# A change to a kernel

A Trainium2 kernel in raw Bass. Each change is traced through the code before it is run; then its result is given, and at the end why.

## The inputs

From the reference program:

~~~python
D_MODEL = 1024
BATCH = 1
SEQ = 1024
DEPTH = 1
DEC_BATCH = 8
DEC_SEQ = 4
PAST_LEN = 2048
PAGE_SIZE = 128
RWKV_HEAD_DIM = 64
RWKV_HEADS = D_MODEL // RWKV_HEAD_DIM
RWKV_WIDTH = RWKV_HEADS * RWKV_HEAD_DIM
DECAY_LORA = 64
AAA_LORA = 64
GATE_LORA = 128
LNX_EPS = 64e-5
RWKV_COLS = 3 * RWKV_WIDTH + DECAY_LORA + AAA_LORA + GATE_LORA
ATTN_HEAD_DIM = 64
HEADS_PER_GROUP = 4
WINDOWS = (128, 512, 2048)
DILATIONS = (1, 4, 16)
N_GROUPS = len(WINDOWS)
ATTN_WIDTH = N_GROUPS * HEADS_PER_GROUP * ATTN_HEAD_DIM
ATTN_OUT_WIDTH = HEADS_PER_GROUP * ATTN_HEAD_DIM
ATTN_SCALE = ATTN_HEAD_DIM ** -0.5
BLOCK = 128
NEG = -1e30
D_FF = 4 * D_MODEL
PLE_DIM = 256
NORM_EPS = 1e-6
IN_COLS = RWKV_COLS + 3 * ATTN_WIDTH + 2 * D_MODEL
kernel_name = "rwkv7_dilated_swa_hybrid_step"
~~~

The reference program's inputs, by name, type and shape:

~~~text
x_prompt: float32 [1, 1024, 1024]
x_sample: float32 [8, 4, 1024]
cache_kv_g0: float32 [1, 8, 128, 2, 4, 64]
cache_kv_g1: float32 [1, 8, 512, 2, 4, 64]
cache_kv_g2: float32 [1, 8, 2048, 2, 4, 64]
state_wkv: float32 [1, 8, 16, 64, 64]
state_shift: float32 [1, 8, 3328]
p_prompt: float32 [1, 1, 1024, 256]
p_sample: float32 [1, 8, 4, 256]
norm_mix: float32 [1, 1024]
w_in: float32 [1, 1024, 7680]
shift_mu: float32 [1, 3328]
decay_w0: float32 [1, 1024]
decay_w2: float32 [1, 64, 1024]
aaa_a0: float32 [1, 1024]
aaa_a2: float32 [1, 64, 1024]
gate_g2: float32 [1, 128, 1024]
k_k: float32 [1, 1024]
k_a: float32 [1, 1024]
r_k: float32 [1, 16, 64]
lnx_w: float32 [1, 1024]
lnx_b: float32 [1, 1024]
w_branch_rwkv: float32 [1, 1024, 1024]
w_branch_attn: float32 [1, 256, 1024]
w_out: float32 [1, 1024, 1024]
norm_mlp: float32 [1, 1024]
w_ff1: float32 [1, 1024, 4096]
w_ff2: float32 [1, 4096, 1024]
norm_ple: float32 [1, 1024]
w_ple: float32 [1, 256, 1024]
w_ple_gate: float32 [1, 1024, 1024]
norm_final: float32 [1024]
~~~

## The kernel

This version passes the check below. Parts that the changes do not touch are left out, as marked.

~~~python
import concourse.bass as bass
from concourse import mybir
from contextlib import ExitStack
F32 = mybir.dt.float32
F32R = mybir.dt.float32r
ACT = mybir.ActivationFunctionType
ALU = mybir.AluOpType
AXX = mybir.AxisListType.X
P = 128
D = 1024
KT = D // P
SEQ = 1024
DB, DS = 8, 4
NS = DB * DS
T = SEQ + NS
# ... lines 16 to 20 left out
GROUPS, HPG = 3, 4
DIL = (1, 4, 16)
STEP = (1, 4, 8)
AW = HPG * HD
BL = 128
NB = SEQ // BL
C = 64
QC = 4
QUADS = SEQ // (C * QC)
QT = QC * C
# ... lines 31 to 35 left out
LEVELS = 6
# ... lines 37 to 52 left out
    out, at = {}, 0
# ... lines 54 to 57 left out
CST, NCST = _columns([("ident", P), ("ident2", HD), ("ones", P), ("ones2", P), ("gram", P), ("gram_s", P), ("level", LEVELS * HD),
# ... lines 59 to 64 left out
class Blocks:
    def __init__(self, banks):
        self.banks = banks
    def __getitem__(self, at):
        rows, c, cols = at
        if isinstance(c, slice):
            return self.banks[rows, :, :]
        return self.banks[rows, c // 2, C * (c % 2):C * (c % 2) + C][:, cols]
class Steps:
    def __init__(self, sem, names, ahead=1):
        self.sem, self.names, self.at, self.ahead, self.first = sem, list(names), 0, ahead, 0
# ... lines 76 to 78 left out
    def done(self, name, ins):
        assert self.names[self.at % len(self.names)] == name, (name, self.names[self.at % len(self.names)])
        self.at += 1
        ins.then_inc(self.sem, 1)
    def wait(self, eng, name, turn):
        eng.wait_ge(self.sem, turn * len(self.names) + ((self.first + self.ahead) * len(self.names) + self.names.index(name) + 1))
# ... lines 85 to 112 left out
class RmsNorm:
    def __init__(self, nc, name, x, gain, cst, out, psum, ctx, top, low=None):
        sb = lambda n, *s: ctx.enter_context(nc.sbuf_tensor(f"{name}_{n}", [P, *s], F32))
        sem = lambda n: top.enter_context(nc.semaphore(f"{name}_{n}"))
        self.nc, self.x, self.gain, self.cst, self.out, self.low, self.psum = nc, x, gain, cst, out, low, psum
# ... lines 118 to 145 left out
    def scalar_high(self, act):
        for k in range(KT):
            act.wait_ge(self.normed, k + 1)
            self.nc.scalar.activation(self.out[:, k, :], self.full[:, k % 2, :], ACT.Copy).then_inc(self.high_done, 1)
# ... lines 150 to 162 left out
def rms_norm(nc, name, x, gain, cst, out, psum, top, store=None, arrive=None):
# ... lines 164 to 193 left out
def attention_projection(nc, top, g, hT, wa, wb, wa_in, wb_in, tables_in, psum, qT, kT, vtok, vnew, k_out, v_out, prefetch):
    with ExitStack() as ctx:
        sem = lambda n: top.enter_context(nc.semaphore(f"{n}{g}"))
        full, evac, v_full, v_evac, stored = (sem(n) for n in ("qk_full", "qk_evac", "v_full", "v_evac", "kv_stored"))
        with nc.Block() as block:
# ... lines 199 to 233 left out
            def _(act):
                for i in range(4):
                    act.wait_ge(full, i + 1)
                    dst = (qT if i < 2 else kT)[:, i % 2, :]
                    nc.scalar.activation(thirds(dst), psum[:, 3 * (i % 2):3 * (i % 2) + 3, 0:TT], ACT.Copy, scale=HD ** -0.5 if i < 2 else 1.0).then_inc(evac, 1)
# ... lines 239 to 244 left out
def prompt_counts(nc, top):
    sem = lambda n: top.enter_context(nc.semaphore(f"att_{n}"))
    names = {"pool": ["q0", "q1"], "score": ["scores"], "pe": ["pt", "pv"], "vec": ["mask", "max"], "out": ["o"], "act": ["e0", "e1", "e2", "e3", "pt"]}
    return [Steps(sem(n), names[n], ahead=2) for n in names], sem("zero"), [sem(f"stored{s}") for s in range(2)]
def attention_prompt(nc, top, g, counts, psum, qT, kT, vtok, att, ident, scratch, prefetch):
    with ExitStack() as ctx:
        sb = lambda n, *s: ctx.enter_context(nc.sbuf_tensor(f"{n}{g}", [P, *s], F32))
# ... lines 252 to 259 left out
        def turns(eng, unit):
            def run(t, half_t, parity):
                first = half_t if g == 1 else t
                both = {0: not (isinstance(t, int) and t == 0), 1: parity == 1, 2: False}[g]
                unit(t, first, both, parity, half_t)
            if g == 0:
                run(0, 0, 0)
                with eng.Fori(0, NB // 2 - 1) as i:
                    run(2 * i + 1, i, 1)
                    run(2 * i + 2, i + 1, 0)
                run(NB - 1, NB // 2 - 1, 1)
            else:
                with eng.Fori(0, NB // 2) as i:
                    run(2 * i, i, 0)
                    run(2 * i + 1, i, 1)
# ... lines 275 to 296 left out
        with nc.Block() as block:
# ... lines 298 to 355 left out
            def _(vec):
# ... lines 357 to 370 left out
                def values(t, f, both, s, k):
                    pe_s.wait(vec, "pv", t)
                    out_s.done("o", nc.vector.tensor_copy(stage[:, s, 0:AW], O))
# ... lines 374 to 405 left out
def sample_scores(nc, top, g, psum, qT, kT, att, K, k_in, scores):
    tt = 1 if g == 0 else DS
    with ExitStack() as ctx:
        Q = ctx.enter_context(nc.sbuf_tensor(f"sq{g}", [P, 2, NS, 32], F32))
        sem = lambda n: top.enter_context(nc.semaphore(f"samp_{n}{g}"))
        k_new, q_up, full, done = (sem(n) for n in ("k_new", "q_up", "full", "done"))
        with nc.Block() as block:
# ... lines 413 to 418 left out
            def _(vec):
                place = att("place").rearrange("p (a t c) -> p a t c", a=2, t=NS)
                for hp in range(2):
                    nc.vector.tensor_tensor(Q[:, hp, :, :], qT[:, hp, SEQ:T][:, :, None].to_broadcast([P, NS, 32]), place[:, hp, :, :], ALU.mult).then_inc(q_up, 1)
                vec.wait_ge(full, 1)
                nc.vector.tensor_tensor(scores[:, g, :], psum[:, 0, 0:SK], att("fresh")[:, g * SK:(g + 1) * SK], ALU.add).then_inc(done, 1)
# ... lines 425 to 435 left out
def sample_attention(nc, top, ctx, psum, att, ident, scores, vnew, V, v_in, v2_in, attn):
    sb = lambda n, s: ctx.enter_context(nc.sbuf_tensor(n, s, F32))
# ... lines 438 to 441 left out
    sem = lambda n: top.enter_context(nc.semaphore(f"sa_{n}"))
    chain, exped, turned, copied, summed, placed = (sem(n) for n in ("chain", "exped", "turned", "copied", "summed", "placed"))
    flat = scores[:, :, :].rearrange("p g k -> p (g k)")
    def vector(vec):
# ... lines 446 to 451 left out
        for g in range(GROUPS):
            nc.vector.tensor_tensor(pn[:, g, :, :], scores[:, g, NCACHE:SK][:, None, :].to_broadcast([P, DB, DS]), att("own8")[:, :, None].to_broadcast([P, DB, DS]), ALU.mult).then_inc(chain, 1)
        vec.wait_ge(turned, 1)
# ... lines 455 to 459 left out
    def placing(act):
        act.wait_ge(summed, 1)
        for hp in range(2):
            for h in range(2):
                rows = slice(h * HD, (h + 1) * HD)
                src = psum[rows, 2 + hp, 0:P].rearrange("p (n h) -> p h n", h=HPG)[:, 2 * hp + h, :]
                nc.scalar.activation(attn[rows, hp, SEQ:T], src, ACT.Copy).then_inc(placed, 1)
    def tensor(pe):
# ... lines 468 to 471 left out
        last.then_inc(turned, 1)
# ... lines 473 to 494 left out
def attention_ends(nc, top, psum, ident, scratch, attn, prefetch, samples):
    with ExitStack() as ctx:
        sb = lambda n, *s: ctx.enter_context(nc.sbuf_tensor(n, [P, NB, *s], F32))
        rows = sb("cg_rows", GROUPS, STG)
        w, wd, nmin, den = sb("cg_w", GROUPS, HPG), sb("cg_wd", GROUPS, HPG), sb("cg_min", HPG), sb("cg_den", HPG)
        sem = lambda n: top.enter_context(nc.semaphore(f"cg_{n}"))
        loaded, chain, exped, summed, turned, placed = (sem(n) for n in ("loaded", "chain", "exped", "summed", "turned", "placed"))
        sample_vector, sample_scalar, sample_placing, sample_tensor, sample_last = samples(ctx)
        with nc.Block() as block:
# ... lines 504 to 509 left out
            def _(vec):
# ... lines 511 to 517 left out
                nc.vector.tensor_tensor(w[:, :, :, :], nmin[:, :, None, :].to_broadcast([P, NB, GROUPS, HPG]), nm, ALU.subtract).then_inc(chain, 1)
# ... lines 519 to 521 left out
                nc.vector.tensor_reduce(den[:, :, :], wd[:, :, :, :].rearrange("p n g h -> p n h g"), AXX, ALU.add).then_inc(chain, 1)
# ... lines 523 to 525 left out
                nc.vector.tensor_tensor(w[:, :, :, :], w[:, :, :, :], den[:, :, None, :].to_broadcast([P, NB, GROUPS, HPG]), ALU.mult).then_inc(chain, 1)
                vec.wait_ge(chain, 7)
                for n in range(NB):
                    vals = rows[:, n, :, 0:AW].rearrange("p g (h e) -> p g h e", h=HPG)
                    nc.vector.tensor_tensor(vals, vals, w[:, n, :, :][:, :, :, None].to_broadcast([P, GROUPS, HPG, HD]), ALU.mult).then_inc(chain, 1)
                    vec.wait_ge(chain, 8 + 2 * n)
                    nc.vector.tensor_tensor(rows[:, n, 0, 0:AW], rows[:, n, 0, 0:AW], rows[:, n, 1, 0:AW], ALU.add).then_inc(chain, 1)
                    vec.wait_ge(chain, 9 + 2 * n)
                    nc.vector.tensor_tensor(rows[:, n, 0, 0:AW], rows[:, n, 0, 0:AW], rows[:, n, 2, 0:AW], ALU.add).then_inc(summed, 1)
            @block.scalar
            def _(act):
# ... lines 537 to 539 left out
                for n in range(NB):
                    act.wait_ge(turned, n + 1)
                    nc.scalar.activation(attn[:, :, n * BL:(n + 1) * BL], psum[:, 4 + n % 2, 0:2 * BL].rearrange("p (a t) -> p a t", a=2), ACT.Copy).then_inc(placed, 1)
                sample_placing(act)
            @block.tensor
            def _(pe):
                sample_tensor(pe)
                for n in range(NB):
# ... lines 548 to 552 left out
                    last.then_inc(turned, 1)
                sample_last(pe)
def rwkv_lora_inputs(nc, top, hT, w_lora, shift0, vec_sb, mu1, cst, psum, low, shift_sb):
    with ExitStack() as ctx:
        sb = lambda n, s: ctx.enter_context(nc.sbuf_tensor(n, s, F32))
# ... lines 558 to 560 left out
        sem = lambda n: top.enter_context(nc.semaphore(n))
        loaded, full, evac, lerp, kept, zero, done = (sem(f"lora_{n}") for n in ("loaded", "full", "evac", "lerp", "kept", "zero", "done"))
        with nc.Block() as block:
# ... lines 564 to 572 left out
            def _(act):
                for i in range(2):
                    acc = psum[:, 3 * i:3 * i + 3, 0:TT]
                    act.wait_ge(full, i + 1)
                    nc.scalar.activation(thirds(raw[:, i, 1:1 + T]), acc, ACT.Copy).then_inc(evac, 1)
                    nc.scalar.activation(thirds(part[:, i, :]), acc, ACT.Copy, scale=mu1[:, 24 + i:25 + i]).then_inc(evac, 1)
# ... lines 579 to 583 left out
            def _(pool):
                for i in range(2):
                    pool.wait_ge(evac, 2 * i + 1)
                    nc.gpsimd.tensor_copy(shift_sb[:, 24 + i, 0:1], raw[:, i, SEQ:SEQ + 1]).then_inc(kept, 1)
                    nc.gpsimd.tensor_copy(shift_sb[:, 24 + i, 1:9], raw[:, i, SEQ + DS:1 + T:DS]).then_inc(kept, 1)
            @block.vector
            def _(vec):
                nc.vector.memset(raw[:, :, 0:1], 0.0).then_inc(zero, 1)
                vec.wait_ge(zero, 1)
                for i in range(2):
                    mu = vec_sb[:, VEC["shift_mu"] + 24 + i:VEC["shift_mu"] + 25 + i]
                    vec.wait_ge(evac, 2 * i + 2)
                    nc.vector.scalar_tensor_tensor(low[:, i, :], raw[:, i, 0:T], mu, part[:, i, :], ALU.mult, ALU.add).then_inc(lerp, 1)
                    vec.wait_ge(lerp, 2 * i + 1)
                    nc.vector.scalar_tensor_tensor(low[:, i, SEQ:T:DS], shift0[:, 24 + i, :], mu, part[:, i, SEQ:T:DS], ALU.mult, ALU.add).then_inc(lerp, 1)
class Turns:
    def __init__(self, sem, names):
        self.sem, self.names, self.at = sem, list(names), 0
        assert len(set(self.names)) == len(self.names)
    def done(self, name, ins):
        assert self.names[self.at % len(self.names)] == name, (name, self.names[self.at % len(self.names)])
        self.at += 1
        ins.then_inc(self.sem, 1)
    def wait(self, eng, name, turn):
        if turn >= 0:
            eng.wait_ge(self.sem, turn * len(self.names) + self.names.index(name) + 1)
def rwkv_pairs(nc, top, hT, w_pair, shift0, s0T, vec_sb, mu1, ka1, cst, psum, low, shift_sb, out, wkv_p, wkv_s):
    with ExitStack() as ctx:
        sb = lambda n, *s: ctx.enter_context(nc.sbuf_tensor(n, [P, *s], F32))
# ... lines 613 to 623 left out
        LT = sb("LT", QC, C)
# ... lines 625 to 629 left out
        Gs, X, XT, SP = sb("Gs", QC, C), sb("X", QC, C), sb("XT", QC, C), sb("SP", C)
# ... lines 631 to 634 left out
        ident, ident2 = cst("ident"), cst("ident2")
        ones2, gram, gram_s, reset = cst("ones2"), cst("gram"), cst("gram_s"), cst("reset")
        level = cst("level").rearrange("p (l c) -> p l c", l=LEVELS)
        tok8 = cst("tok8")
        half = (slice(0, HD), slice(HD, P))
        feat = (slice(0, C), slice(C, P))
        bank = lambda i: psum[:, i, :]
        G = [bank(0).rearrange("p (c t) -> p c t", c=QC), bank(1).rearrange("p (c t) -> p c t", c=QC)]
        TK = bank(0).rearrange("p (c h t) -> p c h t", c=QC, h=2)
        VT = bank(1)[:, 0:QT].rearrange("p (c t) -> p c t", c=QC)
# ... lines 645 to 651 stand in the diff
        samp_straight, samp_inv, samp_inv_t = (bank(2)[:, P + i * C:P + (i + 1) * C].rearrange("p (c t) -> p c t", c=1) for i in range(3))
        samp_TK, samp_VT = bank(2)[:, 0:P].rearrange("p (h t) -> p h t", h=2), bank(2)[:, P:P + C]
        samp_RH, samp_UU = (bank(2)[:, P + i * C:P + (i + 1) * C].rearrange("p (c t) -> p c t", c=1) for i in (1, 2))
        samp_S = bank(2).rearrange("p (b v) -> p b v", b=DB)
        def blocks(tile):
            return tile.rearrange("p (b t) -> p b t", b=DB)
        def turns(name, names):
            return Turns(top.enter_context(nc.semaphore(name)), names)
        sem = lambda n: top.enter_context(nc.semaphore(n))
        zero = sem("rwkv_zero")
        w3_in, lw_in, gw_in = [sem(f"rkv_w_in{z}") for z in range(3)], sem("lora2_w_in"), sem("gate_w_in")
        s0_in, own_in = sem("s0_in"), sem("s0_own_in")
        sp_out, ss_out = (sem(f"wkv_{n}_out") for n in ("prompt", "sample"))
        pe_n = turns("pe_next", ["k", "r", "v"])
        act_n = turns("act_next", ["k", "r", "v"])
        pe_p = turns("pe_prep", ["decay", "aaa", "ksum", "bonus"])
        act_p = turns("act_prep", ["part_k", "part_r", "sig_w", "part_v", "sig_a", "ksq", "t1", "ln", "rn", "pp", "pr", "pi"])
        vec_p = turns("vec_prep", ["lerp_k", "cum", "lerp_r", "nmax", "lerp_v", "rkk", "kkn", "bon"])
# ... lines 670 to 686 stand in the diff
        act_s = turns("act_samp", ["kb", "sv0", "sv1", "v0", "v1", "u1"])
        pool_s = turns("pool_samp", ["b", "k", "kx"])
        pe_o = turns("pe_post", ["centre", "var", "gate"])
        vec_o = turns("vec_post", ["yn", "yb", "out"])
        act_o = turns("act_post", ["cen", "sq", "ln", "rs"])
        where = lambda u: divmod(u, QUADS)
        width = lambda u: WU if u % QUADS == QUADS - 1 else QT
        cols = lambda u: slice(u % QUADS * QT, u % QUADS * QT + width(u))
        wide = lambda tile, u: tile[:, 0:width(u)]
        tail = slice(QT, WU)
        def col(name, j):
            return vec_sb[:, VEC[name] + j:VEC[name] + j + 1]
        def chunks(tile):
            return tile[:, 0:QT].rearrange("p (c t) -> p c t", c=QC)
        def valid(u):
            return 0 <= u < UNITS
        with nc.Block() as block:
            @block.sync
            def _(sp):
# ... lines 706 to 712 left out
                for j in range(PAIRS):
# ... lines 714 to 727 left out
                    vec_q.wait(sp, f"s1{QC - 1}", j * QUADS + QUADS - 1)
# ... lines 729 to 735 left out
            def _(pool):
# ... lines 737 to 747 left out
                def keys(u):
# ... lines 749 to 751 left out
                    pe_q.wait(pool, "tk", u - 1)
# ... lines 753 to 757 left out
                    pool_v.done("before", nc.gpsimd.tensor_tensor(wide(pp[b], v), wide(cs[b], v), wide(sg[b], v), ALU.subtract))
# ... lines 759 to 767 left out
                def sample_keys(u):
                    j, b = u // QUADS, u % 3
                    pe_s.wait(pool, "tk", j - 1)
                    pool_s.done("b", nc.gpsimd.tensor_tensor(samp_BK[:, 0, 0:3:2, 0:NS], av[b][:, None, tail].to_broadcast([P, 2, NS]), cs[b][:, None, tail].to_broadcast([P, 2, NS]), ALU.mult))
                    pool_s.done("k", nc.gpsimd.tensor_tensor(samp_BK[:, 0, 1, 0:NS], km[b][:, tail], cs[b][:, tail], ALU.mult))
                def sample_blocks(j):
                    act_s.wait(pool, "kb", j)
# ... lines 775 to 798 left out
            def _(act):
# ... lines 800 to 807 left out
                def part_keys(v):
# ... lines 809 to 811 left out
                    if valid(v - 3) and (v - 3) % QUADS == QUADS - 1:
                        pool_s.wait(act, "k", (v - 3) // QUADS)
                        vec_s.wait(act, "a1", (v - 3) // QUADS)
                        pe_s.wait(act, "vt", (v - 3) // QUADS)
# ... lines 816 to 819 left out
                def part_values(v):
                    pe_q.wait(act, "vt", v - 3)
# ... lines 822 to 848 left out
                def centres(p):
                    pe_o.wait(act, "centre", p)
                    vec_o.wait(act, "yb", p - 1)
                    act_o.done("cen", nc.scalar.activation(wide(centred, p), wide(mid, p), ACT.Copy))
                    act_o.done("sq", nc.scalar.activation(wide(rinv, p), wide(mid, p), ACT.Square, scale=HD ** -0.5))
                def var_log(p):
                    pe_o.wait(act, "var", p)
                    act_o.done("ln", nc.scalar.activation(wide(rinv, p), wide(side, p), ACT.Ln, bias=cst("lnx_eps")))
                def var_root(p):
                    act_o.wait(act, "ln", p)
                    act_o.done("rs", nc.scalar.activation(wide(rinv, p), wide(rinv, p), ACT.Exp, scale=-0.5))
# ... lines 860 to 865 stand in the diff
                        o = half[1 - h]
                        act_q.done(f"v{h}", nc.scalar.activation(SU[o, :, :, h, :], VT[o, :, None, :].to_broadcast([HD, QC, 2, HD]), ACT.Copy))
                def chain(u, c):
                    if c:
                        vec_q.wait(act, f"s1{c - 1}", u)
                    else:
                        vec_q.wait(act, f"s1{QC - 1}", u - 1)
                        vec_z.wait(act, "z1", u // QUADS)
                        vec_h.wait(act, "pc", u)
                    for h in range(2):
                        act_q.done(f"sp{h}{c}", nc.scalar.activation(SP[half[h], :], SV[half[h], c, h, :], ACT.Copy, scale=PC[half[h], u % 2, c:c + 1]))
                    pe_q.wait(act, f"u{c}", u)
                    act_q.done(f"u1_{c}", nc.scalar.activation(UV[HD:P, c, 1, :], UU[HD:P, c, :], ACT.Copy))
                def sample_values(j):
                    pe_s.wait(act, "vt", j)
                    pool_s.wait(act, "kx", j - 1)
                    act_s.done("kb", nc.scalar.activation(samp_KB[:, :, :], samp_TK, ACT.Copy))
                    for h in range(2):
                        o = half[1 - h]
                        act_s.done(f"sv{h}", nc.scalar.activation(SVs[o, h, :, :], samp_VT[o, None, :].to_broadcast([HD, DB, HD]), ACT.Copy))
                    for h in range(2):
                        o = half[1 - h]
                        act_s.done(f"v{h}", nc.scalar.activation(samp_UV[o, h, :], samp_VT[o, :], ACT.Copy))
                def sample_update(j):
                    pe_s.wait(act, "u", j)
                    act_s.done("u1", nc.scalar.activation(samp_UV[HD:P, 1, :], samp_UU[HD:P, 0, :], ACT.Copy))
                def unit(u):
                    v, p, j = u + 2, u - 1, u // QUADS
                    last = u % QUADS == QUADS - 1
                    if valid(v):
                        part_keys(v)
# ... lines 897 to 916 stand in the diff
                    chain(u, 0)
                    if last:
                        sample_values(j)
                    if valid(u + 3):
                        evacuate(u + 3, "r")
                    if valid(v):
                        decay_before(v)
# ... lines 924 to 932 left out
                    pe_q.wait(act, f"y{QC - 1}", u)
# ... lines 934 to 961 left out
            def _(vec):
# ... lines 963 to 965 left out
                nc.vector.scalar_tensor_tensor(centre[:, :], ones2, -1.0 / HD, ident, ALU.mult, ALU.add).then_inc(zero, 1)
                vec.wait_ge(zero, ZEROED - 1)
                nc.vector.tensor_copy(samp_XT[:, 0, NS:C], ident2[:, NS:C]).then_inc(zero, 1)
                vec.wait_ge(zero, ZEROED)
                def mask_lower(n, h):
                    pe_g.wait(vec, f"gram{h}", n)
                    vec_h.done(f"l{h}", nc.vector.tensor_tensor(LT[half[h], :, :], G[h][half[h], :, 0:C], over(gram[half[h], 0:C]), ALU.mult))
                def mask_mixed(n, h):
                    o = half[1 - h]
                    vec_h.done(f"m{h}", nc.vector.tensor_tensor(H[n % 2][h][o, :, :], G[h][o, :, :], over(gram[o, :]), ALU.mult))
                def mask_rb(n):
                    for h in range(2):
                        vec_q.done(f"rb{h}", nc.vector.tensor_tensor(RB[half[h], :, h, :], G[h][half[h], :, C:P], over(gram[half[h], C:P]), ALU.mult))
                def doubling(n, fill):
                    joined = lambda m: m[:, :, :].rearrange("p (b c) t -> p b (c t)", b=2)
# ... lines 981 to 999 stand in the diff
                        vec_q.done(f"g{i}", nc.vector.tensor_tensor(split(Gs), read(inv[0]), mask(level[:, i, :]), ALU.mult))
# ... lines 1001 to 1008 stand in the diff
                    act_p.wait(vec, f"part_{z}", v)
                    if v % QUADS == QUADS - 1:
                        pool_p.wait(vec, f"first_{z}", j)
                    m = wide(mixed[n][v % 3], v)
                    mu = vec_sb[:, VEC["shift_mu"] + j + n * KT:VEC["shift_mu"] + j + n * KT + 1]
                    vec_p.done(f"lerp_{z}", nc.vector.scalar_tensor_tensor(m, raws[n][:, cols(v)], mu, m, ALU.mult, ALU.add))
                def sums(v):
# ... lines 1016 to 1019 left out
                    vec_p.done("cum", nc.vector.tensor_tensor_scan(wide(cs[v % 3], v), reset[:, cols(v)], wide(sg[v % 3], v), 0.0, ALU.mult, ALU.add))
# ... lines 1021 to 1045 left out
                over = lambda m: m[:, None, :].to_broadcast([m.shape[0], QC, m.shape[1]])
                every = slice(0, QC)
                def receptance(u):
                    act_p.wait(vec, "pr", u)
                    vec_p.wait(vec, "bon", u)
                    pe_q.wait(vec, f"y{QC - 1}", u - 2)
                    for h in range(2):
                        vec_h.done(f"r{h}", nc.vector.tensor_tensor(H[u % 2][h][half[h], :, C:P], chunks(zr[u % 3])[half[h]], chunks(pr[u % 3])[half[h]], ALU.mult))
                def removal(u):
                    for h in range(2):
                        vec_h.done(f"a{h}", nc.vector.scalar_tensor_tensor(H[u % 2][h][half[h], :, 0:C], chunks(kkn[u % 3])[half[h]], -1.0, chunks(pp[u % 3])[half[h]], ALU.mult, ALU.mult))
                    act_q.wait(vec, f"sp1{QC - 1}", u - 2)
                    vec_q.wait(vec, f"s1{QC - 1}", u - 2)
# ... lines 1059 to 1066 left out
                def state_zero(j):
                    vec.wait_ge(sp_out, 32 * j)
                    pe_q.wait(vec, f"y{QC - 1}", j * QUADS - 1)
                    for h in range(2):
                        vec_z.done(f"z{h}", nc.vector.memset(SV[half[h], 0, h, :], 0.0))
                def chain_rhs(u, c):
                    pe_q.wait(vec, f"rhs{c}", u)
                    vec_q.done(f"rhs{c}", nc.vector.tensor_copy(rhs[:, c, :], RH[:, c, :]))
                def chain_update(u, c):
                    pe_q.wait(vec, f"u{c}", u)
                    vec_q.done(f"u0{c}", nc.vector.tensor_copy(UV[0:HD, c, 0, :], UU[0:HD, c, :]))
                def chain_state(u, c):
                    pe_q.wait(vec, f"s{c}", u)
                    act_q.wait(vec, f"sp1{c}", u)
# ... lines 1081 to 1092 left out
                def sample_first(j):
                    pe_s.wait(vec, "G0", j)
                    vec_s.done("g0", nc.vector.tensor_tensor(samp_Gs[:, 0, :], samp_straight[:, 0, :], level[:, 0, :], ALU.mult))
                    vec_s.wait(vec, "g0", j)
                    vec_s.done("x0", nc.vector.tensor_tensor(samp_X[:, 0, :], samp_Gs[:, 0, :], ident2, ALU.add))
                    pe_s.wait(vec, "u", j - 1)
                    for h in range(2):
                        vec_s.done(f"xa{h}", nc.vector.tensor_tensor(samp_XT[half[h], 0, 0:NS], samp_G[h][half[h], 0:NS], cst("level0_t")[half[h], 0:NS], ALU.mult))
                    vec_s.wait(vec, "xa1", j)
                    vec_s.done("xt0", nc.vector.tensor_tensor(samp_XT[:, 0, 0:NS], samp_XT[:, 0, 0:NS], ident2[:, 0:NS], ALU.add))
# ... lines 1103 to 1107 left out
                    vec_s.done("xt1", nc.vector.tensor_tensor(samp_XT[:, 0, :], samp_inv_t[:, 0, :], samp_XT[:, 0, :], ALU.add))
# ... lines 1109 to 1113 left out
                    vec_s.done("u0", nc.vector.tensor_copy(samp_UV[0:HD, 0, :], samp_UU[0:HD, 0, :]))
# ... lines 1115 to 1218 left out
            def _(pe):
# ... lines 1220 to 1254 left out
                def centred_output(p):
                    act_q.wait(pe, "y", p)
# ... lines 1257 to 1272 left out
                def grams(n):
                    vec_h.wait(pe, "a1", n)
                    pool_q.wait(pe, "k", n)
                    for c in range(QC):
                        for h in range(2):
                            last = nc.tensor.matmul(G[h][:, c, :], BK[half[h], c, h:h + 2, :], H[n % 2][h][half[h], c, :], start=True, stop=True)
                            if c == QC - 1:
# ... lines 1280 to 1286 stand in the diff
                                last = nc.tensor.matmul(TK[half[part], c, h, :], BK[:, c, h + part, :], ident[:, half[h]], start=True, stop=True)
                    pe_q.done("tk", last)
                def value_rows(n):
                    for c in range(QC):
                        for h in range(2):
                            last = nc.tensor.matmul(VT[half[1 - h], c, :], chunks(zv[n % 3])[:, c, :], ident[:, half[h]], start=True, stop=True)
                    pe_q.done("vt", last)
                def own(h, c):
                    return half[h]
                def other(h, c):
                    return half[1 - h if c in crossed else h]
                def heads(to_bank, to, stationary, moving, of, c):
                    for h in range(2):
                        last = nc.tensor.matmul(to_bank[to(h, c), c, :], stationary[of(h, c), c, :], ident2[of(h, c), :] if moving is None else moving[of(h, c), c, :], start=True, stop=True)
                    return last
                order = (0, 2, 1, 3)
                def inverse(n, after):
                    vec_h.wait(pe, "l1", n)
                    for i in range(LEVELS):
                        if i:
                            vec_q.wait(pe, f"x{i - 1}", n)
# ... lines 1308 to 1330 stand in the diff
                def sample_gram(u, h):
                    j = u // QUADS
                    if h:
                        pe_s.wait(pe, "gram0", j)
                    else:
                        vec_q.wait(pe, f"xt{LEVELS - 1}", u)
                        vec_s.wait(pe, "a1", j)
                        pool_s.wait(pe, "k", j)
                    nc.tensor.matmul(samp_G[h][:, 0:NS], samp_BK[half[h], 0, h:h + 2, :], blocks(samp_A[h])[half[h], :, 0:DS], start=True, stop=True)
                    pe_s.done(f"gram{h}", nc.tensor.matmul(samp_G[h][:, NS:2 * NS], samp_BK[half[h], 0, h:h + 2, :], samp_R[h][half[h], :], start=True, stop=True))
                def sample_straight(j):
                    vec_s.wait(pe, "rb1", j)
                    pe_s.done("G0", heads(samp_straight, own, samp_LT, None, own, 0))
                def sample_level(j):
                    vec_s.wait(pe, "xt0", j)
# ... lines 1346 to 1349 left out
                def sample_rows(u):
                    j = u // QUADS
                    vec_q.wait(pe, f"xt{LEVELS - 1}", u)
                    vec_s.wait(pe, "xt1", j)
# ... lines 1354 to 1360 left out
                def sample_rhs(j):
                    act_s.wait(pe, "v1", j)
# ... lines 1363 to 1371 left out
                def sample_state(j):
                    vec_s.wait(pe, "u0", j)
# ... lines 1374 to 1387 left out
                def unit(u):
# ... lines 1389 to 1393 left out
                    def fill(count):
                        for _ in range(count):
                            next(product_ahead, None)
                    def next_gram():
                        for _ in range(2):
                            next(next_grams, None)
                    def between(i):
                        if i == 0 and valid(v):
                            decay(v)
                        if i == 1 and valid(p):
                            centred_output(p)
                        if i == 2 and valid(v):
                            rate(v)
                        if i == 3 and valid(v):
                            key_sum(v)
                        fill(FILL_INVERSE[i])
                        if i == 1:
                            key_rows(u)
                        if i == 2:
                            value_rows(u)
                        if i == 4 and valid(p):
                            variance(p)
                    inverse(u, between)
                    act_q.wait(pe, "v1", u)
                    vec_h.wait(pe, "m1", u)
                    act_o.wait(pe, "sq", p)
                    for c in range(QC):
                        if c:
                            vec_q.wait(pe, f"s1{c - 1}", u)
                        elif q:
                            vec_q.wait(pe, f"s1{QC - 1}", p)
                        else:
                            vec_z.wait(pe, "z1", j)
                        for h in range(2):
                            mm = nc.tensor.matmul(RH[other(h, c), c, :], Hs[h][:, c, 0:C], SV[:, c, h, :], start=True, stop=True)
                        pe_q.done(f"rhs{c}", mm)
# ... lines 1430 to 1436 left out
                        vec_q.wait(pe, f"rhs{c}", u)
# ... lines 1438 to 1449 left out
                        vec_q.wait(pe, f"u0{c}", u)
                        act_q.wait(pe, f"u1_{c}", u)
# ... lines 1452 to 1490 left out
def gated_stage(nc, top, name, w_src, width, tiles, psum, x, out, add, low=None, norm=None):
    nb = len(tiles)
    with ExitStack() as ctx:
        sb = lambda n, *s: ctx.enter_context(nc.sbuf_tensor(f"{name}_{n}", [P, *s], F32))
# ... lines 1495 to 1502 left out
        w_in = [top.enter_context(nc.semaphore(f"{name}_w_in{s}")) for s in range(2)]
        pe_s = Steps(top.enter_context(nc.semaphore(f"{name}_pe")), [f"{m}{i}" for i in range(nb) for m in ("gate", "branch")], ahead=2)
        act_s = Steps(top.enter_context(nc.semaphore(f"{name}_act")), [f"gate{i}" for i in range(nb)] + (["high"] if low is not None else []), ahead=2)
        vec_s = Steps(top.enter_context(nc.semaphore(f"{name}_vec")), [f"mul{i}" for i in range(nb)] + [f"add{i}" for i in range(nb - 1 + add)] + (["low"] if low is not None else []), ahead=2)
        def turns(eng, turn):
            with eng.Fori(0, KT // 2) as i:
                for s in range(2):
                    turn(2 * i + s, s, i)
        with nc.Block() as block:
            @block.sync
            def _(sp):
                def turn(t, s, i):
# ... lines 1515 to 1518 left out
            def _(pe):
# ... lines 1520 to 1522 left out
                def turn(t, s, i):
# ... lines 1524 to 1542 left out
            def _(act):
# ... lines 1544 to 1551 left out
                def turn(t, s, i):
# ... lines 1553 to 1572 left out
            if norm is not None:
                @block.gpsimd
                def _(pool):
                    pool_s.begin(pool)
                    def turn(t, s, i):
# ... lines 1578 to 1581 left out
            def _(vec):
# ... lines 1583 to 1585 left out
                def turn(t, s, i):
# ... lines 1587 to 1602 left out
def residual_projection(nc, top, name, w_src, psum, src, x, x_src):
    with ExitStack() as ctx:
# ... lines 1605 to 1607 left out
        w_in = [top.enter_context(nc.semaphore(f"{name}_w_in{s}")) for s in range(2)]
# ... lines 1609 to 1611 left out
        vec_s = Steps(top.enter_context(nc.semaphore(f"{name}_vec")), ["add"], ahead=2)
        x_in = top.enter_context(nc.semaphore(f"{name}_x_in"))
        with nc.Block() as block:
# ... lines 1615 to 1638 left out
            def _(pe):
                pe_s.begin(pe)
                with pe.Fori(0, KT // 2) as i:
                    for s in range(2):
                        pool_s.wait(pe, "low", 2 * i + s)
                        vec_s.wait(pe, "add", 2 * i + s - 2)
# ... lines 1645 to 1654 left out
                        vec_s.done("add", nc.vector.tensor_tensor(row, row, acc[s][:, :, 0:TT], ALU.add))
def mlp(nc, top, w_src, psum, h, ff, x, norm):
    with ExitStack() as ctx:
# ... lines 1658 to 1661 left out
        w_in = [top.enter_context(nc.semaphore(f"ff_w_in{s}")) for s in range(2)]
# ... lines 1663 to 1667 left out
        vec_s = Steps(top.enter_context(nc.semaphore("ff_vec")), [f"low{c}" for c in ups] + [f"add{m}" for m in downs])
# ... lines 1669 to 1671 left out
        with nc.Block() as block:
            @block.sync
            def _(sp):
                with sp.Fori(0, FFQ) as q:
                    for c in chunks:
                        before, turn = chunk(c - 2, q)
                        pool_s.wait(sp, f"low{before}", turn)
# ... lines 1679 to 1687 left out
            def _(pe):
                pe_s.begin(pe)
                norm.tensor(pe)
                with pe.Fori(0, FFQ) as q:
                    for c in ups:
                        pool_s.wait(pe, f"low{c}", q)
                        if c < 2:
                            vec_s.wait(pe, f"add{KT - 2 + c}", q - 1)
# ... lines 1696 to 1699 left out
                    for m in downs:
# ... lines 1701 to 1705 left out
                        if m >= 2:
                            vec_s.wait(pe, f"add{m - 2}", q)
# ... lines 1708 to 1712 left out
            def _(act):
# ... lines 1714 to 1716 left out
                def eighth(q, first):
                    def weights(c):
                        before, turn = chunk(c - 2, q)
                        act.wait_ge(w_in[c % 2], 16 * FFT * q + (16 * (c // 2) + 16))
                        pe_s.wait(act, used(before), turn)
# ... lines 1722 to 1750 left out
def program(nc, ins, outs):
    with ExitStack() as ctx:
        sb = lambda n, s: ctx.enter_context(nc.sbuf_tensor(n, s, F32))
# ... lines 1754 to 1762 left out
        psum = ctx.enter_context(nc.psum_tensor("psum", [P, 8, 512], F32))
        scratch = nc.dram_tensor("attention_rows", (SEQ, GROUPS * STG), F32, kind="Internal").ap()
        sem = lambda n: ctx.enter_context(nc.semaphore(n))
        cst = lambda n: cst_sb[:, CST[n][0]:CST[n][1]]
# ... lines 1767 to 1773 left out
        with nc.Block() as block:
            @block.vector
            def _(vec):
                nc.vector.tensor_scalar(mu1[:, :], vec_sb[:, VEC["shift_mu"]:VEC["shift_mu"] + RT], -1.0, 1.0, ALU.mult, ALU.add).then_inc(derived, 1)
                nc.vector.tensor_scalar(ka1[:, :], vec_sb[:, VEC["k_a"]:VEC["k_a"] + KT], -1.0, 1.0, ALU.mult, ALU.add).then_inc(derived, 1)
        with ExitStack() as c1:
# ... lines 1780 to 1784 left out
            V = [sb1(f"sample_v{g}", [P, DB, 1 if g == 0 else DS, AW]) for g in range(GROUPS - 1)]
# ... lines 1786 to 1792 left out
            with ExitStack() as c2:
# ... lines 1794 to 1800 left out
                for g in range(GROUPS):
# ... lines 1802 to 1804 left out
                    values = [(V[g][:, :, :, :], ins[f"vc{g}"], v_in)] if g < GROUPS - 1 else []
# ... lines 1806 to 1837 left out
def _constants(np):
# ... lines 1839 to 1849 left out
    same = (s // DS == t // DS) & (s < NS) & (t < NS)
# ... lines 1851 to 1854 left out
    at = np.arange(T)
# ... lines 1856 to 1871 left out
    tk = np.concatenate([k, k])
# ... lines 1873 to 1877 left out
def _layout(np, a):
# ... lines 1879 to 1885 left out
    q0, k0, v0, g0 = rw, rw + 3 * AW, rw + 6 * AW, rw + 9 * AW
    heads = lambda c: [w_in[:, c + AW * g:c + AW * (g + 1)] for g in range(GROUPS)]
# ... lines 1888 to 1936 left out
def kernel(**inputs):
# ... lines 1938 to 1942 left out
    ins = {k[3:]: nc.dram_tensor(k, v.shape, F32, kind="ExternalInput").ap() for k, v in arrays.items()}
# ... lines 1944 to 1948 left out
~~~

## The check

Each version is built for the chip and then run in the instruction-level simulator with its race detector on. The run must end, and the outputs must be finite and agree with the reference within bounds. A version can fail by a data race, a semaphore race, a deadlock, NaN or inf, wrong values, a read of memory that it has not written, or a refusal by the build. The simulator fills memory that was never written with NaN and refuses most reads of bytes that still belong to an earlier tile. The race detector takes semaphore waits and drains, with what follows from them, as order. Queue order serves between TensorE's matmuls and transposes, except in the row-tile case below; on another engine it does not order a compute instruction's write after an earlier compute instruction's read, whatever the distance. It also counts as data races, when nothing orders them, two engines on one PSUM bank and 32-partition quadrant, reads included; two matmuls from different row tiles of one tiling mode into one bank and quadrant; and two Pool instructions in which different Q7 cores both read or both write the same 16 partitions, the cores being counted from each operand's start partition. A wait on an engine's compute instruction covers its earlier compute instructions. Most reads of SBUF or PSUM bytes last written under another tensor's name are refused, padding included.

## Change 1, to the kernel above

~~~diff
--- before.py
+++ after.py
@@ -645,7 +645,7 @@
         Y, mid = bank(3)[:, 0:QT].rearrange("p (c t) -> p c t", c=QC), bank(3)
         crossed = range(QC // 2, QC)
         inv = [*(Blocks(psum[:, 4:6, m * QT // 2:(m + 1) * QT // 2]) for m in range(2)), bank(2)[:, 0:QT].rearrange("p (c t) -> p c t", c=QC)]
-        straight, turned_lt = bank(4)[:, 0:QT].rearrange("p (c t) -> p c t", c=QC), bank(2)[:, QT:2 * QT].rearrange("p (c t) -> p c t", c=QC)
+        straight = bank(4)[:, 0:QT].rearrange("p (c t) -> p c t", c=QC)
         RH, UU, SS = inv[0], inv[1], bank(5)[:, QT:2 * QT].rearrange("p (c t) -> p c t", c=QC)
         ahead, side = bank(6), bank(7)
         samp_G = [bank(2)[:, 2 * NS * h:2 * NS * h + 2 * NS] for h in range(2)]
@@ -670,17 +670,14 @@
         pool_v = turns("pool_prep", ["before", "kmod", "bb"])
         pool_p = turns("pool_pair", [f"{m}_{z}" for z in "krv" for m in ("keep", "keep8", "first")])
         vec_z = turns("vec_zero", ["z0", "z1"])
-        def inv_pe(levels, more=[]):
-            names, late = ["G0", *more], iter(("tk", "vt"))
-            for i in range(1, levels):
-                names += [f"G{i}", *[m for m in (next(late, None),) if m], *([f"W{i}"] if i < levels - 1 else []), f"WT{i}"]
-            return names + list(late)
-        inv_vec = lambda levels: ["g0", "x0", "rb0", "rb1", "xa0", "xa1", "xc", "xt0"] + [f"{m}{i}" for i in range(1, levels) for m in ("g", "x", "xt") if not (m == "x" and i == levels - 1)]
+        rows_at = {1: ["tk"], 2: ["vt"]}
+        inv_pe = ["G0"] + [m for i in range(1, LEVELS) for m in (f"G{i}", f"T{i - 1}", *rows_at.get(i, []), f"W{i}" if i < LEVELS - 1 else f"WT{i}")]
+        inv_vec = ["g0", "x0", "rb0", "rb1"] + [m for i in range(1, LEVELS) for m in (f"g{i}", f"x{i}" if i < LEVELS - 1 else f"xt{i}")]
         pe_g = turns("pe_gram", ["gram0", "gram1"])
         vec_h = turns("vec_first", ["r0", "r1", "a0", "a1", "pc", "l0", "l1", "m0", "m1"])
-        pe_q = turns("pe_quad", [*inv_pe(LEVELS, ["turn"]), *[f"{m}{c}" for c in range(QC) for m in ("rhs", "u", "s", "y")]])
-        vec_q = turns("vec_quad", [*inv_vec(LEVELS), *[f"{m}{c}" for c in range(QC) for m in ("rhs", "u0", "s0", "s1")]])
-        act_q = turns("act_quad", ["kb", "v0", "v1", *[f"{m}{c}" for c in range(QC) for m in ("sp0", "sp1", "u1_")], "y"])
+        pe_q = turns("pe_quad", [*inv_pe, *[f"{m}{c}" for c in range(QC) for m in ("rhs", "u", "s", "y")]])
+        vec_q = turns("vec_quad", [*inv_vec, *[f"{m}{c}" for c in range(QC) for m in ("rhs", "u0", "s0", "s1")]])
+        act_q = turns("act_quad", ["xt0", "kb", "xt1", "v0", "v1", "xt2", "xt3", "xt4", *[f"{m}{c}" for c in range(QC) for m in ("sp0", "sp1", "u1_")], "y"])
         pool_q = turns("pool_quad", ["b", "k"])
         pe_s = turns("pe_samp", ["gram0", "gram1", "G0", "G1", "WT1", "tk", "vt", "rhs", "u", "s", "y"])
         vec_s = turns("vec_samp", ["r0", "r1", "a0", "a1", "l0", "l1", "ma0", "mr0", "ma1", "mr1", "rb0", "rb1", "g0", "x0", "xa0", "xa1", "xt0", "g1", "xt1", "rhs", "u0", "new", "dec"])
@@ -860,6 +857,9 @@
                 def keys(u):
                     pe_q.wait(act, "tk", u)
                     act_q.done("kb", nc.scalar.activation(KB[:, :, :, :], TK, ACT.Copy))
+                def turned(u, i):
+                    pe_q.wait(act, f"T{i}", u)
+                    act_q.done(f"xt{i}", nc.scalar.activation(XT[:, :, :], inv[2], ACT.Copy))
                 def values(u):
                     pe_q.wait(act, "vt", u)
                     for h in range(2):
@@ -897,20 +897,27 @@
                         part(v, "r")
                         decay(v)
                         part_values(v)
+                    turned(u, 0)
                     keys(u)
                     if valid(p):
                         centres(p)
+                    turned(u, 1)
                     if valid(v):
                         rate(v)
                         squares(v)
                     values(u)
                     if valid(u + 3):
                         evacuate(u + 3, "k")
+                    turned(u, 2)
                     if valid(v):
                         key_scale(v)
+                    turned(u, 3)
+                    if valid(v):
                         key_log(v)
                     if valid(p):
                         var_log(p)
+                    turned(u, 4)
+                    if valid(p):
                         var_root(p)
                     if valid(v):
                         key_root(v)
@@ -981,19 +988,12 @@
                     mask = lambda m: m[:, None, None, :].to_broadcast([P, 2, 2, C])
                     read = lambda m: m[:, every, :].rearrange("p b (c t) -> p b c t", c=2)
                     split = lambda m: m[:, :, :].rearrange("p (b c) t -> p b c t", b=2)
-                    few = lambda m: m[:, None, :].to_broadcast([m.shape[0], QC // 2, C])
                     pe_q.wait(vec, "G0", n)
                     vec_q.done("g0", nc.vector.tensor_tensor(Gs[:, :, :], straight, over(level[:, 0, :]), ALU.mult))
                     vec_q.wait(vec, "g0", n)
                     vec_q.done("x0", nc.vector.tensor_tensor(X[:, :, :], Gs[:, :, :], over(ident2), ALU.add))
                     pe_q.wait(vec, f"y{QC - 1}", n - 1)
                     mask_rb(n)
-                    for h in range(2):
-                        vec_q.done(f"xa{h}", nc.vector.tensor_tensor(XT[half[h], 0:QC // 2, :], G[h][half[h], 0:QC // 2, 0:C], few(cst("level0_t")[half[h], :]), ALU.mult))
-                    pe_q.wait(vec, "turn", n)
-                    vec_q.done("xc", nc.vector.tensor_tensor(XT[:, QC // 2:QC, :], turned_lt[:, QC // 2:QC, :], few(cst("level0_t")), ALU.mult))
-                    vec_q.wait(vec, "xc", n)
-                    vec_q.done("xt0", nc.vector.tensor_tensor(XT[:, :, :], XT[:, :, :], over(ident2), ALU.add))
                     fill(0)
                     for i in range(1, LEVELS):
                         pe_q.wait(vec, f"G{i}", n)
@@ -1001,8 +1001,9 @@
                         if i < LEVELS - 1:
                             pe_q.wait(vec, f"W{i}", n)
                             vec_q.done(f"x{i}", nc.vector.tensor_tensor(joined(X), inv[1][:, every, :], joined(X), ALU.add))
-                        pe_q.wait(vec, f"WT{i}", n)
-                        vec_q.done(f"xt{i}", nc.vector.tensor_tensor(XT[:, :, :], inv[2], XT[:, :, :], ALU.add))
+                        else:
+                            pe_q.wait(vec, f"WT{i}", n)
+                            vec_q.done(f"xt{i}", nc.vector.tensor_tensor(XT[:, :, :], inv[2], XT[:, :, :], ALU.add))
                         fill(i)
                 def lerp(v, z):
                     n, j = "rkv".index(z), v // QUADS
@@ -1280,7 +1281,7 @@
                                 pe_g.done(f"gram{h}", last)
                             yield
                 def key_rows(n):
-                    vec_q.wait(pe, "xa1", n)
+                    vec_q.wait(pe, "rb1", n)
                     for c in range(QC):
                         for h in range(2):
                             for part in range(2):
@@ -1308,23 +1309,25 @@
                         for c in order:
                             last = heads(inv[0] if i else straight, other if i else own, LT, X if i else None, own, c)
                         pe_q.done(f"G{i}", last)
-                        if i == 0:
+                        if i == 1:
                             if n % QUADS == 0:
                                 vec_s.wait(pe, "new", n // QUADS - 1)
                             if n % QUADS == QUADS - 1:
                                 vec_s.wait(pe, "xt1", n // QUADS)
-                            for c in crossed:
-                                for h in range(2):
-                                    last = nc.tensor.matmul(turned_lt[other(h, c), c, :], ident2[own(h, c), :], LT[own(h, c), c, :], start=True, stop=True)
-                            pe_q.done("turn", last)
+                        if i:
+                            for c in order:
+                                last = heads(inv[2], other, X, None, own, c)
+                            pe_q.done(f"T{i - 1}", last)
                         after(i)
                         if i == 0:
                             continue
                         vec_q.wait(pe, f"g{i}", n)
+                        act_q.wait(pe, f"xt{i - 1}", n)
                         if i < LEVELS - 1:
                             for c in order:
                                 last = heads(inv[1], own, XT, Gs, other, c)
                             pe_q.done(f"W{i}", last)
+                            continue
                         for c in order:
                             last = heads(inv[2], other, Gs, XT, other, c)
                         pe_q.done(f"WT{i}", last)
~~~

### Trace

1. The hunks in order.
 - 645: drops `turned_lt` (bank 2, columns 256 to 511) and keeps `straight` in bank 4.
 - 670: rebuilds the name lists of `pe_quad`, `vec_quad` and `act_quad`; "turn", "WT1" to "WT4", "xa0", "xa1", "xc" and VectorE's "xt0" to "xt4" leave, while T0 to T4 and five ACT names enter.
 - 860: adds ACT `turned(u, i)`, which copies `inv[2]` (bank 2, columns 0 to 255) into `XT`.
 - 897: places `turned(u, 0..4)` in the ACT unit and splits two `if` groups.
 - 981, 1001: VectorE no longer builds `XT` except at level 5.
 - 1280: `key_rows` waits "rb1" in place of "xa1".
 - 1308: TensorE turns X into bank 2 at each level from 1 on, waits for ACT's copy, and skips WT except at level 5.

2. Do the counters match the issue order? With LEVELS = 6, `inv_pe` is G0, G1, T0, tk, W1, G2, T1, vt, W2, G3, T2, W3, G4, T3, W4, G5, T4, WT5. `inverse` at i=0 does G0 and continues. At i=1 it does G1, T0, then `after(1)` runs `key_rows` (tk), then W1. At i=2: G2, T1, `value_rows` (vt), W2. At i=5: G5, T4, WT5. They agree, so the assert in `done` holds.

3. VectorE: g0, x0, rb0, rb1, then g1, x1 up to g4, x4, then g5, xt5; `doubling` does exactly this. ACT: `turned(u,0)`, `keys` (kb), `turned(u,1)`, `values` (v0, v1), `turned` 2, 3, 4, then the chain names. The list "xt0", "kb", "xt1", "v0", "v1", "xt2", "xt3", "xt4" agrees.

4. Is the algebra kept? X_i = X + X·G, so the old update XT + GᵀXᵀ is the transpose of X_i. `heads(inv[2], other, X, None, own, c)` computes X[own]ᵀ @ ident2 and puts it in the `other` half. W reads `XT` and `Gs` at `other`; G_i put `Gs` there through `heads(inv[0], other, LT, X, own, c)`. The halves line up and the values are right, if the writes land.

5. Do the new matmuls of T respect the row tiles? `crossed` is range(2, 4). `own(h, c)` is half[h], and `other` is half[1-h] for c in 2, 3. Loop `for c in order` with order (0, 2, 1, 3), operands of 64 partitions:
 - c=0, h=0: stationary and moving at partitions 0 to 63, output partitions 0 to 63.
 - c=0, h=1: rows 64 to 127, output 64 to 127.
 - c=2, h=0: rows 0 to 63, output 64 to 127.
 - c=2, h=1: rows 64 to 127, output 0 to 63.
 - c=1 and c=3 repeat the pattern.
 The row tile follows from where the operands start in SBUF. So output quadrants 0 and 1 receive from row tile 0 (c=0, h=0) and from row tile 64 (c=2, h=1).

6. Are those in one bank? `inv[2]` is `bank(2)[:, 0:QT]` rearranged to `p c t`; chunk c takes columns 64c to 64c+63 of bank 2. All four chunks are in bank 2. By contrast `inv[0]` and `inv[1]` are `Blocks(psum[:, 4:6, ...])`, whose index is `c // 2`: chunks 0, 1 go to bank 4 and chunks 2, 3 to bank 5. There the crossed chunks, whose row half differs from the output half, never share a bank with the straight ones, so G_i and W_i are clean.

7. How did the old code use bank 2? WT is `heads(inv[2], other, Gs, XT, other, c)`: operands and output in the same half, hence one row tile per quadrant. "turn" wrote only crossed chunks, again one row tile per quadrant (rows of half[h] into half[1-h]). The first WT came after waits on VectorE. So each burst was uniform; the T burst is not.

8. Could something order (c=0, h=0) before (c=2, h=1)? Between them the loop in `heads` issues only matmuls; the one increment is on the last, `pe_q.done(f"T{i - 1}", last)`, and no wait stands inside. The Trainium skill's PSUM page says different row tiles may not access one bank at the same time, that software must synchronise them, and that two such writes into one bank × quadrant raise a collision or give silently wrong sums. Queue order does not serve across row tiles by the check. The outputs use disjoint columns, but the rule is by bank and quadrant, not by address. The suspicion holds: c=0, h=0 against c=2, h=1 on bank 2, quadrants 0 and 1, and the mirror c=0, h=1 against c=2, h=0 on quadrants 2 and 3. It is met at T0 of the first unit, u=0, and again at T1 to T4.

9. Remaining places. Does T_i overwrite bank 2 while ACT reads it? `act_q.wait(pe, f"xt{i - 1}", n)` stands before W_i, and T_i is issued later on TensorE, so no. WT5 is also behind the wait on xt4. VectorE's xt5 reads `XT` after waiting WT5, which itself waited xt4, so ACT's write is covered.

10. Does T_{i-1} read X while VectorE rewrites it? x_i waits W_i, which comes after T_{i-1} on TensorE; a wait covers earlier instructions. T_{i-1} reads X after `vec_q.wait(pe, f"x{i - 1}", n)`.

11. Is `key_rows` safe with "rb1"? Bank 0 is overwritten by TK; the removed xa0 and xa1 were the later readers of G, and rb1 is now the last printed read in `doubling`. Where `mask_mixed` is called is left out.

12. Deadlock? T0 needs only x0; xt0 needs T0; W1 needs xt0 and g1; the loop advances. Within ACT, `keys` needs tk, issued before W1; `values` needs vt, before W2. `centres(p)` needs "centre", issued at `between(1)`. What VectorE's `fill` steps wait for stands in lines left out, so whether a fill waits on `var_root`, now behind `turned(u, 4)`, cannot be read. No cycle shows in the printed lines.

13. Operands are legal: ACT may read PSUM and write SBUF, [128, 4, 64] on both sides, and `XT` is fully written by xt0 before W1 reads it.

14. Weighing: the counters, algebra and handshakes close. The T burst mixes row tiles in bank 2 with nothing between, certain at the first unit on any schedule. The forecast is a data race reported between TensorE matmuls in bank 2; a hidden fill deadlock ranks well below it.

Verdict before the run: it fails with a data race (chance of passing: 4 in 100).

### Result

The version failed with a data race.

~~~text
PsumBankConflict: PSUM bank conflict (core 0): PE WRITE(psum) and the earlier PE WRITE(psum) both use PSUM bank 2, partitions 64-95, and nothing orders them: the earlier instruction is PE instruction #1512 and engine PE is only synchronized with PE instructions through #1492. PSUM collision: two Tensor Engine matmuls from different row tiles (stationary operands at SBUF partitions 64 and 0, tiling mode 64x64) write the same PSUM bank quadrant (partitions 64-127 and 64-127) without ordering. The PE array runs different row tiles of one tiling mode concurrently; on trn2 this is NRT error 1004 (PSUM_COLLISION) at 4 or more fp32 columns per matmul and silently wrong sums at 1-2 columns.
Prior Instruction I-10288 :  PE Matmult out=[dt.float32@psum_set+263168:[[4096, 64], [1, 64]]] in=[dt.float32@cst_sb_set+142080:[[2218, 64], [1, 64]], dt.float32@X_set+16384:[[256, 64], [1, 64]]] start_tensor_calc=True stop_tensor_calc=True tile_size=(64, 64) tile_position=(64, 64) 
Current Instruction I-10289 :  PE Matmult out=[dt.float32@psum_set+263296:[[4096, 64], [1, 64]]] in=[dt.float32@cst_sb_set+128:[[2218, 64], [1, 64]], dt.float32@X_set+128:[[256, 64], [1, 64]]] start_tensor_calc=True stop_tensor_calc=True tile_size=(64, 64) tile_position=(0, 64) 
~~~

## Trying a fix

Steps 5 and 8 found this. Prior output offset 263168 is bank 2, chunk 0, h=1, tile (64, 64); current 263296 is chunk 2, h=0, tile (0, 64): step 8's mirror pair. The repair must put a completion wait between straight and crossed chunks.

~~~diff
--- before.py
+++ after.py
@@ -672,5 +672,5 @@
         vec_z = turns("vec_zero", ["z0", "z1"])
         rows_at = {1: ["tk"], 2: ["vt"]}
-        inv_pe = ["G0"] + [m for i in range(1, LEVELS) for m in (f"G{i}", f"T{i - 1}", *rows_at.get(i, []), f"W{i}" if i < LEVELS - 1 else f"WT{i}")]
+        inv_pe = ["G0"] + [m for i in range(1, LEVELS) for m in (f"G{i}", f"TS{i - 1}", f"T{i - 1}", *rows_at.get(i, []), f"W{i}" if i < LEVELS - 1 else f"WT{i}")]
         inv_vec = ["g0", "x0", "rb0", "rb1"] + [m for i in range(1, LEVELS) for m in (f"g{i}", f"x{i}" if i < LEVELS - 1 else f"xt{i}")]
         pe_g = turns("pe_gram", ["gram0", "gram1"])
@@ -1316,5 +1316,9 @@
                                 vec_s.wait(pe, "xt1", n // QUADS)
                         if i:
-                            for c in order:
+                            for c in range(QC // 2):
+                                last = heads(inv[2], other, X, None, own, c)
+                            pe_q.done(f"TS{i - 1}", last)
+                            pe_q.wait(pe, f"TS{i - 1}", n)
+                            for c in crossed:
                                 last = heads(inv[2], other, X, None, own, c)
                             pe_q.done(f"T{i - 1}", last)
~~~

Each half of the burst now keeps one row tile per quadrant, and the wait on TS orders the halves, as `sample_gram` does with "gram0". The wait on ACT's xt orders one level's burst before the next, and T4 before WT5. Five names join `pe_quad` in issue order, so waits by name follow. The main risk is a fault the race hid: a VectorE `fill` step in left-out lines that waits for ACT work now behind `turned`. Chance of passing: 80 in 100.

The patched version passed the check.

The patched version passed the check but was not run on a chip. The patch cures the fault: the wait on "TS" makes the straight matmuls complete before the crossed ones start in bank 2. It gives up the overlap between the two halves of each T burst and adds one wait on TensorE at each level from 1 on. A wait is not the only repair, although the try says that it must be one: straight and crossed chunks in different banks, as in `inv[0]`, would also keep the row tiles apart. The run confirms that no left-out `fill` step deadlocks on the later ACT work in the simulator. No printed line shows another place to mend.

## Why change 1 failed

The deciding rule, from the Trainium skill's PSUM page and from the check, is that different row tiles of one tiling mode need ordering in one bank and quadrant. In the earlier kernel, WT read and wrote at `other`, and `turned_lt` took crossed chunks only, so each burst kept one row tile per quadrant.

A chip would be harmed: the page measures error 1004 at four or more columns, and here there are 64.

The trace in hindsight. Steps 5, 6 and 8 decided it, and they hold: mixed halves, a single bank, and no wait inside the burst. Step 8's "mirror" pair is the one reported; it comes before the pair that step led with, because c=2, h=0 is issued before c=2, h=1.

One clause is false: step 12's "T0 needs only x0". At i=1 `vec_s.wait(pe, "new", n // QUADS - 1)` stands before T0 where n % QUADS is 0, and `vec_s.wait(pe, "xt1", n // QUADS)` where it is QUADS - 1. The forecast did not rest on it.

Steps 11 and 12 rested on left-out lines: where `mask_mixed` is called, and what the fills wait for. The patched version keeps `key_rows` on "rb1" and `turned(u, 4)` before `var_root`, and it ends without a race or deadlock in the simulator. So neither doubt was a fault under this check.

To carry over. When a TensorE burst gets a new output buffer or new operand halves, tabulate each matmul's operand start partition, output quadrants and bank. Matmuls from two row tiles of one tiling mode that write one bank and quadrant with nothing that orders one's completion before the other can collide, even on disjoint columns.
